# A change to a kernel

A Trainium2 kernel in raw Bass. Each change is traced through the code before it is run; then its result is given, and at the end why.

## The inputs

From the reference program:

~~~python
D_MODEL = 1024
BATCH = 1
SEQ = 1024
DEPTH = 1
CHUNK = 64
MAX_STREAM_CHUNKS = 64
POOL_WINDOWS = (2, 4, 8, 16)
POOL_GROUPS = len(POOL_WINDOWS)
D_POOL = D_MODEL // 2
POOL_GW = D_POOL // POOL_GROUPS
D_CONV = D_MODEL // 2
CONV_WIDTH = 31
N_HEADS = 8
QK_NOPE = 64
QK_ROPE = 32
V_HEAD = 64
Q_LORA = 384
KV_LORA = 256
ROPE_THETA = 10000.0
Q_BLOCK = 128
N_BRANCH = 3
OFF_CONV = D_POOL
OFF_Q = OFF_CONV + 2 * D_CONV
OFF_KV = OFF_Q + Q_LORA
OFF_KR = OFF_KV + KV_LORA
OFF_GATE = OFF_KR + QK_ROPE
D_IN = OFF_GATE + N_BRANCH * D_MODEL
IN_SPLITS = (OFF_CONV, OFF_Q, OFF_KV, OFF_KR, OFF_GATE)
N_EXPERTS = 16
N_GROUPS = 4
EXPERTS_PER_GROUP = N_EXPERTS // N_GROUPS
TOPK_GROUPS = 1
TOP_K = 2
D_EXPERT = 512
MOE_BLOCK = 128
D_PLE = 256
DEEPNORM_ALPHA = (2 * DEPTH) ** 0.25
DEEPNORM_BETA = (8 * DEPTH) ** -0.25
LN_EPS = 1e-5
RMS_EPS = 1e-6
CTX_LEN = 256
GRID_W = 64
ATTN_HEADS = 4
ATTN_HEAD_DIM = 64
ATTN_V_DIM = 2 * ATTN_HEAD_DIM
ATTN_V_W = ATTN_HEADS * ATTN_V_DIM
def setup_inputs(seed=0):
    out = dict(first_inputs(seed))
    for name, value in second_inputs(seed + 1).items():
        if name != "x":
            out[name + "_2"] = value
    return out
def setup_inputs(seed=0):
    import zlib
    import numpy as np
    out = dict(_drawn_inputs(seed))
    spreads = {}
    factors = {'conv_ln_b': 2.713,
     'q_norm_g': 3.519,
     'kv_norm_g': 3.328,
     'norm_post_ffn_2': 4.045,
     'lambda_q2_2': 5.23,
     'lambda_k2_2': 3.92,
     'subln_g_2': 2.773}
    for name, (base, spread) in spreads.items():
        noise = np.random.default_rng([zlib.crc32(name.encode()), seed]).standard_normal(out[name].shape)
        drawn = base * np.exp(spread * noise) if base else spread * noise
        out[name] = jnp.asarray(drawn.astype(out[name].dtype))
    for name, factor in factors.items():
        out[name] = (out[name] * factor).astype(out[name].dtype)
    return out
~~~

## The kernel

This version passes the check below. Parts that the changes do not touch are left out, as marked.

~~~python
from contextlib import ExitStack
import numpy as np
import concourse.bass as bass
from concourse import mybir
F32 = mybir.dt.float32
I32 = mybir.dt.int32
F32R = mybir.dt.float32r
ALU = mybir.AluOpType
ACT = mybir.ActivationFunctionType
AX = mybir.AxisListType.X
P = 128
S = 1024
D = 1024
NT = S // P
ND = D // P
HALF = 512
# ... lines 17 to 19 left out
NH1, NOPE, ROPE, VH = 8, 64, 32, 64
QD = NOPE + ROPE
TAPS = 31
PADZ = 32
PADU = 16
WINDOWS = (2, 4, 8, 16)
NE, NG, EPG = 16, 4, 4
# ... lines 27 to 34 left out
NDN = 4
GATE_W = 3 * ND * P
LAM_INIT = 0.8 - 0.6
BIG = 1e30
COLS = {}
def _columns():
    at = 0
# ... lines 42 to 55 left out
BASE = 2560
UPPER = BASE + 20672
class Chain:
    def __init__(self, eng, sem, start=0):
        self.eng, self.sem, self.start, self.n = eng, sem, start, 0
    def did(self, ins):
        ins.then_inc(self.sem, 1)
        self.n += 1
    def wait(self):
        self.eng.wait_ge(self.sem, self.start + self.n)
    def step(self, ins):
        self.did(ins)
        self.wait()
class Core:
    def __init__(self, nc, ctx, ins, out):
        self.nc, self.ins, self.out = nc, ins, out
        self.regions = {}
        self.loaded = nc.alloc_semaphore("constants_loaded")
# ... lines 74 to 76 left out
        self.ps = ctx.enter_context(nc.psum_tensor("banks", [P, 8, HALF], F32))
    def open_upper(self, ctx, name, dt=F32, first=UPPER, end=ARENA):
        self.regions[first] = end, ctx.enter_context(self.nc.sbuf_tensor(name, [P, end - first], dt))
    def place(self, at, *shape, parts=P, dt=None):
        n = int(np.prod(shape))
        first, end, tensor = 0, UPPER, self.arena
        for x in self.regions:
            if first < x <= at:
                first, (end, tensor) = x, self.regions[x]
        assert at + n <= end, (at, shape)
        v = tensor[0:parts, at - first:at - first + n]
        if dt is not None:
            v = v.bitcast(dt)
        if len(shape) == 2:
            v = v.rearrange("p (a b) -> p a b", a=shape[0])
        elif len(shape) == 3:
            v = v.rearrange("p (a b c) -> p a b c", a=shape[0], b=shape[1])
        return v
    def col(self, name, a=0, b=None):
        at, n = COLS[name]
        return self.arena[:, at + a:at + (n if b is None else b)]
    def semaphore(self, name):
        sem = self.nc.alloc_semaphore(name)
        self.used.append(sem)
        return sem
# ... lines 102 to 129 left out
    got = core.loaded
# ... lines 131 to 152 left out
    for out, turn in ((sin_arg, 0.0), (cos_arg, 0.25)):
        chain.step(v.tensor_scalar(out, ang, float(1 / two_pi), turn, ALU.mult, ALU.add))
        chain.step(v.tensor_scalar(out, out, magic, magic, ALU.add, ALU.subtract))
    for out, turn, tmp in ((sin_arg, 0.0, pos_i.bitcast(F32)), (cos_arg, 0.25, pos_i.bitcast(F32))):
# ... lines 157 to 161 left out
def norm_and_modulation(core, x_at, xhat_dram, hT, at, mod_dram, trig_dram):
    nc, ps = core.nc, core.ps
    sem = lambda n: core.semaphore("n1_" + n)
    loaded = [sem(f"loaded{i}") for i in range(NT)]
    (w_loaded, stats, rstd_done, xhat_done, turned, taken, stored, steps, pool_steps, b_loaded, act_ready,
     done, mod_taken, mod_stored, pos_loaded, trig_args, trig) = map(
# ... lines 168 to 177 left out
    row = core.place(at, HALF)
    bias = core.place(at + HALF, HALF)
# ... lines 180 to 185 left out
    with nc.Block() as block:
# ... lines 187 to 247 left out
        def _(a):
# ... lines 249 to 254 left out
            for b in range(2):
# ... lines 256 to 258 left out
                for k in range(ND):
                    n = ND * b + k
                    a.wait_ge(turned, n + 1)
                    a.activation(hT[:, k, b * HALF:(b + 1) * HALF], ps[:, n % 6, :], ACT.Identity,
                                 bias=core.col("ln_in_b", k, k + 1),
                                 scale=core.col("ln_in_g", k, k + 1)).then_inc(taken, 1)
# ... lines 265 to 271 left out
class Taps:
    def __init__(self, v, core, m, tapped, made=None):
        self.v, self.core, self.z, self.acc, self.tapped = v, core, m["z"], m["acc"], tapped
        self.made = list(made or [0] * 4)
        self.base = list(self.made)
    def one(self, ch):
        v, core, k = self.v, self.core, self.made[ch]
        acc = self.acc[:, ch, :]
        src = self.z[:, ch, k + PADZ - TAPS + 1:k + PADZ - TAPS + 1 + S]
# ... lines 281 to 290 left out
        for _ in range(n):
# ... lines 292 to 299 left out
        for _ in range(SLOT):
# ... lines 301 to 303 left out
def first_projections(core, m):
    nc, ps, hT, u, z, acc, lat = core.nc, core.ps, m["hT"], m["u"], m["z"], m["acc"], m["lat"]
    sem = lambda n: core.semaphore("in_" + n)
    loaded, high_made, low_made, taken = ([sem(f"{n}{i}") for i in range(2)] for n in (
        "w", "high", "low", "taken"))
    done, cleared, h_high, h_low = map(sem, ("done", "cleared", "h_high", "h_low"))
# ... lines 310 to 312 left out
    at = m["split"]
# ... lines 314 to 318 left out
    with nc.Block() as block:
# ... lines 320 to 353 left out
        def _(a):
            def high(k):
                a.activation(rounded(hh[:, k, :]), hT[:, k, :], ACT.Copy).then_inc(h_high, 1)
            def split(i, j):
# ... lines 358 to 360 left out
                a.activation(rounded(fl(wh[j])), fl(w[j]), ACT.Copy).then_inc(high_made[j], 1)
# ... lines 362 to 375 left out
            def keep(i, dst, first, shift, more):
                for j in range(2):
                    a.wait_ge(done, i * 2 + j + 1)
                    core.waited(a)
                    for c in range(2):
                        at = shift + c * HALF
                        t = a.activation(dst[:, bass.ds(i * 2 + (j - 2 * first), 1), at:at + HALF],
                                         ps[:, 2 * j + c:2 * j + c + 1, :], ACT.Copy)
                    t.then_inc(taken[j], 1)
                    if more:
                        split(i + 1, j)
# ... lines 387 to 392 left out
        def _(v):
            def low(k):
                v.wait_ge(h_high, k + 1)
                v.tensor_tensor(rounded(hl[:, k, :]), hT[:, k, :], plain(hh[:, k, :]),
                                ALU.subtract).then_inc(h_low, 1)
            def split(i, j):
                v.wait_ge(high_made[j], i + 1)
                v.tensor_tensor(rounded(fl(wl[j])), fl(w[j]), plain(fl(wh[j])),
                                ALU.subtract).then_inc(low_made[j], 1)
# ... lines 402 to 424 left out
                for j in range(2):
                    if i + 1 < NPAIR:
                        split(i + 1, j)
                    taps.some(SLOT)
# ... lines 429 to 436 stand in the diff
        sp.dma_start(dst, src[bass.ds(h, 1)].rearrange("a r s -> (a r) s")).then_inc(got, 16)
    sp.dma_start(k[NOPE:QD], m["kr"]).then_inc(got, 16)
KSWAP, UQ, QSWAP, UKV, UV, POOLED, UNITS = 0, 1, 7, 9, 13, 17, 21
def evicted(n):
# ... lines 441 to 445 left out
def heads_and_branches(core, m):
    nc, ps, lat, u, acc, vt = core.nc, core.ps, m["lat"], m["u"], m["acc"], m["vt"]
    sem = lambda n: core.semaphore("hb_" + n)
# ... lines 449 to 451 left out
    (uq_loaded, ukv_loaded, pw_loaded, trig_loaded, rows_stored, squared, geared, summed, rooted, inverted, scaled,
     made, turned, levels, pooled, mixed, added, centred, squared_c, var_summed, var_rooted, var_inverted, normed,
     shaped, pool_steps) = map(sem, (
         "uq_loaded", "ukv_loaded", "pw_loaded", "trig_loaded", "rows_stored", "squared", "geared", "summed",
         "rooted", "inverted", "scaled", "made", "turned", "levels", "pooled", "mixed", "added", "centred",
         "squared_c", "var_summed", "var_rooted", "var_inverted", "normed", "shaped", "pool_steps"))
    at = m["free"]
    def take(*shape, parts=P):
        nonlocal at
        n = int(np.prod(shape))
        at += n
# ... lines 463 to 474 stand in the diff
    sent = [*range(UQ, UQ + 4), *range(UKV, UKV + 4)]
    for x, n in enumerate(sent):
        dest[n] = st[x % 2]
    bank = lambda n: 4 + 2 * (n % 2)
    first_taps = taps_made()
    def wait_evicted(eng, n):
        who, count = evicted(n)
        eng.wait_ge(out[who], count)
    with nc.Block() as block:
        @block.sync
        def _(sp):
            sp.dma_start(wuq, core.ins["w_uq_k"]).then_inc(uq_loaded, 16)
            for g in range(P // 16):
                here = slice(16 * g, 16 * g + 16)
                for dst, x in ((sin_t, 1 + g % 2), (cos_t, 0)):
                    sp.dma_start(dst[here].rearrange("f (b n) -> f b n", n=P),
                                 m["trig"][x].rearrange("(b f) n -> f b n", f=16)).then_inc(trig_loaded, 16)
# ... lines 492 to 500 left out
            sp.dma_start(m["kr"], lat[0:ROPE, 5, :]).then_inc(rows_stored, 16)
            store(4)
            store(5)
            for g in range(2):
                sp.wait_ge(turned, g + 2)
# ... lines 506 to 519 stand in the diff
                b = bank(n)
                if n >= 2:
                    wait_evicted(pe, n - 2)
                for c in range(2):
# ... lines 524 to 527 left out
            def sums(b, tiles, ready, first):
                for k, rows in enumerate(tiles):
                    pe.wait_ge(ready, first + k + 1)
                    for c in range(2):
                        t = pe.matmul(ps[:, b + c, :], core.col("ones"), col(rows, c), start=(k == 0),
                                      stop=(k == len(tiles) - 1), skip_group_check=True)
                return t
            unit(KSWAP, 1, lambda k, c: core.col("swap")[0:ROPE, 0:ROPE],
                 lambda k, c: col(lat[0:ROPE, 5, :], c), ROPE)
            sums(0, sq[0:3], squared, 0).then_inc(summed, 1)
            sums(2, sq[3:5], squared, 3).then_inc(summed, 1)
# ... lines 539 to 555 left out
            sums(2, sqc, squared_c, 0).then_inc(var_summed, 1)
# ... lines 557 to 569 left out
        def _(a):
            def evict(n):
                src = ps[:, bank(n):bank(n) + 2, :]
# ... lines 573 to 586 left out
            def root(dst, b, n, eps, done):
                a.activation(halves(dst), ps[:, b:b + 2, :], ACT.Sqrt, bias=core.col(eps),
                             scale=1.0 / n).then_inc(done, 1)
# ... lines 590 to 605 left out
            for k in range(4):
                a.wait_ge(normed, k + 1)
                a.activation(acc[:, k, :], acc[:, k, :], ACT.Silu, bias=core.col("conv_ln_b", k, k + 1),
                             scale=core.col("conv_ln_g", k, k + 1)).then_inc(shaped, 1)
# ... lines 610 to 613 left out
        def _(v):
# ... lines 615 to 626 left out
            def invert(x, ready, count, done):
                v.wait_ge(ready, count)
                v.reciprocal(rs[x], rs[x]).then_inc(done, 1)
# ... lines 630 to 658 left out
            for k in range(4):
                v.wait_ge(centred, k + 1)
                v.tensor_tensor(acc[:, k, :], acc[:, k, :], rs[0], ALU.mult).then_inc(normed, 1)
        @block.gpsimd
        def _(g):
# ... lines 664 to 683 left out
            rope(lat[0:ROPE, 5, :], ksw, ROPE)
            for x in range(2):
                wait_evicted(g, QSWAP + x)
                rope(qraw[x], qsw[x], P)
def latent_attention(core, m):
# ... lines 689 to 720 stand in the diff
                g.tensor_copy(rounded(hh[:, x, :]), hT[:, x, :]).then_inc(h_high, 1)
                g.wait_ge(h_high, x + 1)
                g.tensor_tensor(rounded(hl[:, x, :]), hT[:, x, :], plain(hh[:, x, :]),
# ... lines 724 to 835 stand in the diff
    sem = lambda n: core.semaphore("mg_" + n)
    p_loaded, stored = ([sem(f"{n}{i}") for i in range(2)] for n in ("p", "stored"))
    g_loaded = m["wg_loaded"]
    high_made, low_made, gates_made, gated, made, used, ready, steps = map(sem, (
        "high", "low", "gates_made", "gated", "made", "used", "ready", "steps"))
    GW, PW, NU, NB = GATE_W, 12 * P + 4, 6, 3
    piece = lambda t, b: t[:, b * ND * P:(b + 1) * ND * P]
    hh, hl = m["hh"], m["hl"]
    at = m["split"]
    wh, wl = core.place(at, GW), core.place(at + GW, GW)
    at = m["free"]
# ... lines 847 to 849 left out
    wg = m["wg"]
    NSG = 4
    sg = [core.place(m["hT_at"] + 2 * GW + i * HALF, HALF) for i in range(NSG)]
    last = ND // 2 - 1
    with nc.Block() as block:
        @block.sync
        def _(sp):
# ... lines 857 to 863 stand in the diff
            def store(it, j):
# ... lines 865 to 871 stand in the diff
                    load(it + 1, j)
            store(last, 0)
            store(last, 1)
# ... lines 875 to 877 left out
        def _(pe):
            with pe.Fori(0, ND // 2) as it:
                for j in range(2):
                    n0 = it * (2 * NU) + j * NU
                    for n in range(NU):
                        c, b = n // 3, n % 3
                        if c == 0:
                            pe.wait_ge(low_made, it * (2 * NB) + j * NB + b + 1)
# ... lines 886 to 903 left out
        def _(a):
            def split(it, j):
                a.wait_ge(g_loaded[j], it * 16 + 16)
                for b in range(NB):
                    a.activation(rounded(piece(wh, b)), piece(wg[j], b), ACT.Copy).then_inc(high_made, 1)
            split(0, 0)
            def turn(it, j, nxt):
                n0 = it * (2 * NU) + j * NU
                a.wait_ge(p_loaded[j], it * 16 + 16)
                for n in range(NU):
                    b = n % 3
                    a.wait_ge(gates_made, n0 + n + 1)
                    a.wait_ge(used, n0 + n + 9)
                    a.activation(sg[(n + j * NU) % NSG], ps[:, n, :], ACT.Sigmoid,
                                 bias=wp[j][:, 12 * P + b:12 * P + b + 1]).then_inc(gated, 1)
                if nxt:
                    split(*nxt)
# ... lines 921 to 926 left out
        def _(v):
            v.sem_inc(used, 2 * NU)
            def split(it, j):
                for b in range(NB):
                    v.wait_ge(high_made, it * (2 * NB) + j * NB + b + 1)
                    v.tensor_tensor(rounded(piece(wl, b)), piece(wg[j], b), plain(piece(wh, b)),
                                    ALU.subtract).then_inc(low_made, 1)
            split(0, 0)
            def turn(ch, it, j, nxt):
# ... lines 936 to 967 left out
def flat2(ps, b):
    return ps[:, b:b + 2, :].rearrange("p a b -> p (a b)")
def output_and_norm(core, m):
    nc, ps = core.nc, core.ps
    sem = lambda n: core.semaphore("og_" + n)
# ... lines 973 to 979 left out
    at = m["low"]
# ... lines 981 to 985 left out
    at = m["st_at"]
    st, mv, rstd = core.place(at, 12), core.place(at + 12, 2), core.place(at + 16, 1)
    at = m["split"]
# ... lines 989 to 995 left out
    with nc.Block() as block:
# ... lines 997 to 1042 left out
        def _(pe):
# ... lines 1044 to 1056 left out
            def turn(n):
                pe.wait_ge(h_ready, n + 1)
                if n:
                    pe.wait_ge(moved, n)
                for k in range(ND):
                    t = pe.transpose(ps[:, 2 + k // 4, (k % 4) * P:(k % 4 + 1) * P],
                                     b[f"h{n % 2}"][:, k * P:(k + 1) * P], core.col("ident"))
                t.then_inc(turned, 1)
# ... lines 1065 to 1107 left out
        def _(v):
# ... lines 1109 to 1133 left out
            def keep(n):
                v.wait_ge(routed, n + 1)
                v.tensor_copy(m["logits"][:, n * NE:(n + 1) * NE], ps[:, 4, 0:NE]).then_inc(kept, 1)
# ... lines 1137 to 1160 left out
    nc, ps = core.nc, core.ps
    sem = lambda n: core.semaphore("rt_" + n)
# ... lines 1163 to 1166 left out
    at = m["free"]
    def take(*shape):
        nonlocal at
        n = int(np.prod(shape))
        at += n
        return core.place(at - n, *shape)
    aff, sel, tmp, selm, oh1, oh2, pick, rank = (take(NT, NE) for _ in range(8))
    pair, gs = take(NT * NG), take(NT * NG)
    keep, gtmp = take(NT, NG), take(NT, NG)
    peak, wk, off = take(NT), take(NT, 2), take(NT + 1, NE)
    nb, pend, pstart = take(NE), take(NE), take(NE)
# ... lines 1178 to 1180 left out
    place, lane = take(2 * NT), take(P)
    above, in_block, in_row = take(2 * NT, NBLK + 1), take(2 * NT, NBLK), take(2 * NT, P)
    row, bias, both = take(2, HALF), take(2, HALF), take(ND, 2)
# ... lines 1184 to 1310 left out
def grouped_experts(core, m):
    nc, ps = core.nc, core.ps
    sem = lambda n: core.semaphore("e1_" + n)
    NU, NS, W = 4, 6, 2 * D
    loaded = [sem(f"slab{s}") for s in range(NS)]
    high_made = {True: sem("high_up"), False: sem("high_down")}
    low_made = {True: sem("low_up"), False: sem("low_down")}
# ... lines 1318 to 1323 left out
    at = m["low"]
    def take(*shape, dt=None):
        nonlocal at
        n = int(np.prod(shape))
        at += n
        return core.place(at - n, *shape, dt=dt)
# ... lines 1330 to 1333 left out
    at = UPPER
# ... lines 1335 to 1345 left out
            def load(j, up):
                e = sp.value_load(plan[0:1, bass.ds(j, 1)], min_val=0, max_val=NE - 1)
                need = sp.value_load(plan[0:1, bass.ds(j + NBLK, 1)], min_val=0, max_val=1)
                src = core.ins["exp_up_k"] if up else core.ins["exp_down_k"]
                for s in slabs[up]:
                    c = (s - slabs[up][0]) * W
                    sp.wait_ge(low_made[up], count(up, j, s))
                    core.waited(sp)
                    sp.dma_start(raw[s], src[bass.ds(e, 1), :, c:c + W].rearrange("a p n -> (a p) n"),
                                 cond=need, bounds_check="skip_entire_dma").then_inc(loaded[s], 16)
# ... lines 1356 to 1468 left out
            def step(j, more):
                if more:
                    for s in range(NU - 1):
                        split(j + 1, s)
                silu(j)
                if more:
                    move_x(j + 1)
                    split(j + 1, NU - 1)
                move_h(j)
                if not isinstance(j, int) or j:
                    take_y(j - 1)
                for s in range(NU, NS):
                    split(j, s)
# ... lines 1482 to 1507 left out
            def step(j, more):
                if more:
                    for s in range(NU - 1):
                        split(j + 1, s)
                gate(j)
                if more:
                    move_x(j + 1)
                    split(j + 1, NU - 1)
                move_h(j)
                for s in range(NU, NS):
                    split(j, s)
# ... lines 1519 to 1523 left out
    nc, ps, xnT = core.nc, core.ps, m["xnT"]
    sem = lambda n: core.semaphore("ce_" + n)
# ... lines 1526 to 1538 left out
    at = m["free"]
    def take(*shape, dt=None):
        nonlocal at
        n = int(np.prod(shape))
        if at < UPPER < at + n:
            at = UPPER
        at += n
        return core.place(at - n, *shape, dt=dt)
# ... lines 1547 to 1551 left out
    at = early["rest"]
# ... lines 1553 to 1557 left out
    at = UPPER + 2 * D
# ... lines 1559 to 1562 left out
    at = m["split"]
# ... lines 1564 to 1829 left out
def second_projections(core, m):
    nc, ps, xnT = core.nc, core.ps, m["xnT"]
    sem = lambda n: core.semaphore("p2_" + n)
    loaded, taken = ([sem(f"{n}{i}") for i in range(2)] for n in ("w", "taken"))
    (x_high, x_low, high_made, low_made, done, tables, swapped, sined, cosined, added, gated, steps) = map(sem, (
        "x_high", "x_low", "high", "low", "done", "tables", "swapped", "sined", "cosined", "added", "gated", "steps"))
    w = [core.place(m["free"] + i * D, ND, P) for i in range(2)]
    at = m["split"]
# ... lines 1838 to 1841 left out
    q, k, v1, u, gb = (m[n] for n in ("q", "k", "v", "u2", "gb"))
# ... lines 1843 to 1847 left out
    NU, NR, MIXED, V = len(units), 8, 12, 20
    turned = [dst for _, dst, _ in units[:NR]]
# ... lines 1850 to 1902 left out
            def take(n):
                _, dst, width = units[n]
                if dst is None:
                    return
                j = n % 2
                a.wait_ge(done, n + 1)
                if n == V:
                    a.wait_ge(added, NR)
                    a.wait_ge(gated, 4)
                a.activation(dst, ps[:, 3 * j:3 * j + 3, :].rearrange("p a b -> p (a b)")[:, 0:width], ACT.Copy)\
                 .then_inc(taken[j], 1)
# ... lines 1914 to 1967 left out
    nc, ps = core.nc, core.ps
    q, k, v1, vt = (m[n] for n in ("q", "k", "v", "v2"))
    qa, ql, ka, o = m["qa"], m["ql"], m["ka"], m["o2"]
    sem = lambda n: core.semaphore("da_" + n)
    scored, biased, exped, k_high, k_low, q_high, q_low, q_copied = ([sem(f"{n}{i}") for i in range(2)] for n in (
        "scored", "biased", "exped", "k_high", "k_low", "q_high", "q_low", "q_copied"))
    v_turned, v_moved, k_split, q_split = ([sem(f"{n}{h}") for h in range(NH2)] for n in (
        "v_turned", "v_moved", "k_split", "q_split"))
    combined, turned, moved, summed, kept, steps, gained, squared, normed, pool_steps = map(sem, (
        "combined", "turned", "moved", "summed", "kept", "steps", "gained", "squared", "normed", "pool_steps"))
    e, at_ = m["e2"], m["a2"]
    at = m["free_too"]
    def take(*shape):
        nonlocal at
        n = int(np.prod(shape))
        at += n
        return core.place(at - n, *shape)
    G = NH2 * NT
    nb, den, inv, ratio = take(4), take(4), take(4), take(4)
# ... lines 1987 to 1992 left out
    where = lambda g: (g // NT, g % NT)
# ... lines 1994 to 2049 left out
            def sums(g):
                h, _ = where(g)
                pe.wait_ge(moved, 3 * g + 3)
                for t in range(NK2):
                    own = at_[g % 2][t // 8]
                    ins = pe.matmul(ps[:, 7, 0:P], own[:, t % 8, :], vt[t // 8][:, t % 8, h * P:(h + 1) * P],
                                    start=(t == 0), stop=(t == NK2 - 1), skip_group_check=True)
                ins.then_inc(summed, 1)
# ... lines 2058 to 2090 left out
            def bias(g, i):
                x = 2 * (g % 2) + i
                v.wait_ge(scored[i], g + 1)
                v.tensor_reduce(nb[:, x:x + 1], rows[i], AX, ALU.max, negate=True).then_inc(biased[i], 1)
# ... lines 2095 to 2106 left out
            def keep(g):
                h, i = where(g)
                x = 2 * (g % 2)
                v.wait_ge(summed, g + 1)
                v.tensor_scalar(o[:, h, i * P:(i + 1) * P], ps[:, 7, 0:P], inv[:, x:x + 1], None,
                                ALU.mult).then_inc(kept, 1)
# ... lines 2113 to 2134 left out
            def exp(g, i):
                x = 2 * (g % 2) + i
                a.wait_ge(biased[i], g + 1)
                if g >= 2:
                    if i == 0:
                        a.wait_ge(combined, g - 1)
                    else:
                        a.wait_ge(turned, 3 * (g - 1))
                a.activation(e[g % 2][:, i, :], rows[i], ACT.Exp, bias=nb[:, x:x + 1],
                             accum_out=den[:, x:x + 1]).then_inc(exped[i], 1)
            def move(g, r):
                lo, hi = GROUPS[r]
                a.wait_ge(turned, 3 * g + r + 1)
                if g >= 2:
                    a.wait_ge(summed, g - 1)
                a.activation(at_[g % 2][r // 2][:, lo % 8:lo % 8 + hi - lo, :],
                             ps[:, BANK[r], 0:(hi - lo) * P].rearrange("p (a b) -> p a b", b=P), ACT.Copy)\
                 .then_inc(moved, 1)
# ... lines 2153 to 2213 left out
    nc, ps = core.nc, core.ps
    sem = lambda n: core.semaphore("mo_" + n)
# ... lines 2216 to 2219 left out
     turned, moved, routed, kept, steps, pool_steps, ff_cleared) = map(sem, (
         "zeroed", "staged", "made", "squared", "rooted", "taken", "h_ready",
         "h_squared", "h_rooted", "x_ready", "turned", "moved", "routed", "kept", "steps",
         "pool_steps", "ff_cleared"))
    o_turned, o_moved, router_loaded = map(sem, ("o_turned", "o_moved", "router"))
# ... lines 2225 to 2228 left out
    at = m["split"]
    def take(*shape):
        nonlocal at
        n = int(np.prod(shape))
        at += n
        return core.place(at - n, *shape)
# ... lines 2235 to 2239 left out
    at = UPPER
# ... lines 2241 to 2414 left out
def expert_choice(core, m):
    nc, ps = core.nc, core.ps
    sem = lambda n: core.semaphore("ec_" + n)
    centred, exped, ready, turned, steps, chosen, back, kept, flipped = map(sem, (
        "centred", "exped", "ready", "turned", "steps", "chosen", "back", "kept", "flipped"))
    at = m["free"]
    HT, NP = NT // 2, 2 * NE
    def take(n, parts=P, dt=None):
        nonlocal at
        at += n
        return core.place(at - n, n, parts=parts, dt=dt)
# ... lines 2426 to 2432 left out
    with nc.Block() as block:
# ... lines 2434 to 2438 left out
        def _(v):
# ... lines 2440 to 2451 left out
            for r in range(CAP // 8):
                best, where = val[:, 8 * r:8 * r + 8], idx[:, 8 * r:8 * r + 8]
# ... lines 2454 to 2485 left out
def chosen_experts(core, m):
    nc, ps = core.nc, core.ps
    sem = lambda n: core.semaphore("e2_" + n)
    raw, loaded = m["ring"], m["ring_loaded"]
    (high_made, low_made, used, gathered, x_turned, x_high, x_low, silu_done, h_ready,
     h_turned, h_high, h_low, y_ready, added, h_loaded) = map(sem, (
         "high", "low", "used", "gathered", "x_turned", "x_high", "x_low", "silu_done",
         "h_ready", "h_turned", "h_high", "h_low", "y_ready", "added", "h_loaded"))
    at = m["free"]
    def take(*shape, dt=None):
        nonlocal at
        n = int(np.prod(shape))
        at += n
        return core.place(at - n, *shape, dt=dt)
    x, sg, h, yo = take(D), take(FE2), take(FE2), take(D)
    at = m["split"]
# ... lines 2502 to 2511 left out
    with nc.Block() as block:
        @block.sync
        def _(sp):
            for n, (kind, e, k) in enumerate(slabs):
                if n < RAW:
                    continue
                src = core.ins["gate_up2"][e * ND + k] if kind == "up" else core.ins["down2"][e * NDN + k]
# ... lines 2519 to 2675 left out
def last_residual(core, m):
    nc = core.nc
    sem = lambda n: core.semaphore("lr_" + n)
    loaded = [sem(f"loaded{i}") for i in range(NT)]
    squared, rooted, ready, stored, pool_steps, scaled = map(sem, (
        "squared", "rooted", "ready", "stored", "pool_steps", "scaled"))
    at = m["free"]
# ... lines 2683 to 2687 left out
    with nc.Block() as block:
# ... lines 2689 to 2697 left out
        def _(a):
            for i in range(NT):
# ... lines 2700 to 2702 left out
                a.activation(sq, ff[i], ACT.Square, accum_out=ss[:, i:i + 1]).then_inc(squared, 1)
# ... lines 2704 to 2717 left out
def build(nc, ins, out):
    with ExitStack() as ctx:
        core = Core(nc, ctx, ins, out)
        small = NCOLS
        def keep(*shape, **kw):
            nonlocal small
            n = int(np.prod(shape))
            small += n
            assert small <= BASE, small
            return core.place(small - n, *shape, **kw)
        def at(x):
            return BASE + x
        def run(stage, *args):
            stage(core, *args)
        dram = core.scratch
        m = {
# ... lines 2734 to 2740 stand in the diff
            "logits": keep(P), "weights": keep(2 * NT), "dest": keep(2 * NT, dt=I32),
            "plan": keep(3 * NBLK, dt=I32),
            "slot_token": keep(NBLK, dt=I32), "mod_cols": keep(4 * ND), "tiny": keep(4), "neg_lam": keep(1),
            "logits2": keep(P), "ec_weight": keep(NE), "ec_token": keep(NE, dt=I32),
# ... lines 2745 to 2752 left out
        m["oT"] = core.place(at(12352), 4, S)
        run(load_constants)
        with ExitStack() as own:
            core.open_upper(own, "upper_norm")
            run(norm_and_modulation, at(8192), m["xhat"], m["hT"], UPPER, m["mod"], m["trig"])
        lat_end = at(27008)
# ... lines 2759 to 2778 stand in the diff
        core.open_upper(kind, "upper_split_h", F32R, lat_end, m["free"])
        m["hh"], m["hl"] = core.place(lat_end, ND, S), core.place(lat_end + ND * S, ND, S)
        m["wg"] = [core.place(at(0) + i * GATE_W, GATE_W) for i in range(2)]
# ... lines 2782 to 2787 stand in the diff
        core.open_upper(kind, "upper_split_gates", F32R, m["split"])
        run(merge, m)
        kind.close()
        core.regions = {}
        kind = ExitStack()
        ada_end = at(29056)
        core.open_upper(kind, "upper_output", F32, UPPER, ada_end)
        m["low"], m["split"], m["wr_at"], m["st_at"] = at(0), ada_end, at(20480), at(28864)
        m["ada"] = [core.place(x, ND, HALF) for x in (at(12288), at(16384), UPPER, at(24768))]
# ... lines 2797 to 2799 left out
        core.regions = {UPPER: core.regions[UPPER]}
# ... lines 2801 to 2806 left out
        core.regions = {}
        m["y_stored"] = core.semaphore("y_stored")
        first = at(15364)
        m["early"] = {
# ... lines 2811 to 2816 left out
            "h_loaded": [core.semaphore(f"early_h{i}") for i in range(2)],
            "p_loaded": [core.semaphore(f"early_p{i}") for i in range(2)],
            "gate_loaded": [core.semaphore(f"early_gate{i}") for i in range(4)],
# ... lines 2820 to 2829 left out
        core.regions = {}
# ... lines 2831 to 2926 left out
def kernel(**inputs):
# ... lines 2928 to 2931 left out
    at = {"pool": 0, "a": 512, "gate": 1024, "cq": 1536, "ckv": 1920, "kr": 2176, "gates": 2208}
# ... lines 2933 to 2949 left out
    row = (axis // 64).astype(np.float32)[:, None] * inv
# ... lines 2951 to 2984 left out
    ins = {k: nc.dram_tensor("in_" + k, v.shape, I32 if v.dtype == np.int32 else F32,
                             kind="ExternalInput").ap() for k, v in arrays.items()}
# ... lines 2987 to 2990 left out
~~~

## The check

Each version is built for the chip and then run in the instruction-level simulator with its race detector on. The run must end, and the outputs must be finite and agree with the reference within bounds. A version can fail by a data race, a semaphore race, a deadlock, NaN or inf, wrong values, a read of memory that it has not written, or a refusal by the build. The simulator fills memory that was never written with NaN and refuses most reads of bytes that still belong to an earlier tile.

## Change 1, to the kernel above

~~~diff
--- before.py
+++ after.py
@@ -429,8 +429,8 @@
             assert taps.made == taps_made(), (taps.made, taps_made())
             for ch in range(4):
                 v.wait_ge(tapped[ch], taps.made[ch])
-def load_heads(sp, m, h, j):
-    q, k, got = m["q1"][j], m["k1"][j], m["q_loaded"][j]
+def load_heads(sp, m, h, x, j):
+    q, k, got = m["q1"][x][j], m["k1"][x][j], m["q_loaded"][x][j]
     for dst, src in ((q[0:NOPE], m["qn"].rearrange("t (h r) s -> (t h) r s", h=2)),
                      (q[NOPE:QD], m["qr"].rearrange("t (h r) s -> (t h) r s", h=4)),
                      (k[0:NOPE], m["kn"].rearrange("t (h r) s -> (t h) r s", h=2))):
@@ -463,12 +463,11 @@
         return core.place(at - n, *shape, parts=parts)
     t1, t2 = take(PADU + S), take(PADU + S)
     wp, ksw = take(4, P), take(S, parts=ROPE)
-    qsw = [take(S) for _ in range(2)]
     wuq, wukv = take(3, 6 * P), take(2, 2 * HALF)
     sin_t, cos_t = take(S), take(S)
     st, qraw, more, rs = ([take(S) for _ in range(2)] for _ in range(4))
     sq = [st[0], st[1], qraw[0], more[0], more[1]]
-    sqc = [*more, take(S), take(S)]
+    qsw, sqc = more, [core.place(m["z_at"] + k * S, S) for k in range(4)]
     halves = lambda t: t.rearrange("p (a b) -> p a b", a=2)
     col = lambda t, c: t[:, c * HALF:(c + 1) * HALF]
     dest = {KSWAP: ksw, UQ + 4: qraw[0], UQ + 5: qraw[1], QSWAP: qsw[0], QSWAP + 1: qsw[1]}
@@ -506,14 +505,18 @@
                 sp.dma_start(m["qr"][g], qraw[g]).then_inc(rows_stored, 16)
             store(6)
             store(7)
+            for t in range(4):
+                wait_evicted(sp, UV + t)
+                sp.dma_start(m["v1"][2 * t:2 * t + 2].rearrange("t p n -> p t n"), vt[:, 2 * t:2 * t + 2, :])\
+                  .then_inc(rows_stored, 16)
             sp.wait_ge(made, POOLED)
-            sp.wait_ge(rows_stored, 16 * 3)
+            sp.wait_ge(rows_stored, 16 * 7)
             for q in stored:
                 sp.wait_ge(q, 16 * 4)
             for j in range(2):
-                load_heads(sp, m, j, j)
+                load_heads(sp, m, j, 0, j)
             for j in range(2):
-                sp.wait_ge(m["q_loaded"][j], 16 * 4)
+                sp.wait_ge(m["q_loaded"][0][j], 16 * 4)
         @block.tensor
         def _(pe):
             def unit(n, kk, lhs, rhs, rows=P):
@@ -689,32 +692,32 @@
     nc, ps, vt, oT = core.nc, core.ps, m["vt"], m["oT"]
     sem = lambda n: core.semaphore("at_" + n)
     q_loaded = m["q_loaded"]
-    scored, biased, exped, turned, moved, summed, normed, steps, o_turned, o_moved, h_high, h_low = map(sem, (
-        "scored", "biased", "exped", "turned", "moved", "summed", "normed", "steps", "o_turned",
-        "o_moved", "h_high", "h_low"))
-    q, k = m["q1"], m["k1"]
+    v_loaded = [sem(f"v{t}") for t in range(NT)]
+    scored, biased, exped, normed, turned, moved, summed, kept, steps, h_high, h_low = map(sem, (
+        "scored", "biased", "exped", "normed", "turned", "moved", "summed", "kept", "steps", "h_high", "h_low"))
     at = UPPER + 4 * S
     e = [core.place(at + i * S, S) for i in range(2)]
     tiny = core.place(at + 2 * S, 16)
-    at = m["free"]
-    pt = [core.place(at + i * S, NT, P) for i in range(2)]
-    o = core.place(at + 2 * S, NT, NH1 * VH)
+    pt = [core.place(m["free"] + i * S, NT, P) for i in range(2)]
     hT, hh, hl = m["hT"], m["hh"], m["hl"]
     mx, nb, den, rec = (tiny[:, 4 * i:4 * i + 4] for i in range(4))
     scale = float(QD) ** -0.5
     N = 2 * NT
+    G = N * NH1 // 2
+    where = lambda g: (g // N, g % N // 2, g % 2)
     with nc.Block() as block:
         @block.sync
         def _(sp):
-            with sp.Fori(1, NH1 // 2) as it:
+            for t in range(NT):
+                sp.dma_start(vt[:, t, :], m["v1"][t]).then_inc(v_loaded[t], 16)
+            sp.wait_ge(h_low, ND)
+            for it in range(1, NH1 // 2):
+                if it >= 2:
+                    sp.wait_ge(scored, N * (it - 1))
                 for j in range(2):
-                    sp.wait_ge(scored, it * N + (NT * j + NT))
-                    load_heads(sp, m, it * 2 + j, j)
-            sp.wait_ge(h_low, ND)
-            for j in range(2):
-                sp.dma_start(m["wg"][j], core.ins["merge_w"][j][:, 0:GATE_W]).then_inc(m["wg_loaded"][j], 16)
-            for j in range(2):
-                sp.wait_ge(m["wg_loaded"][j], 16)
+                    load_heads(sp, m, 2 * it + j, it % 2, j)
+            sp.dma_start(m["wg"][0], core.ins["merge_w"][0][:, 0:GATE_W]).then_inc(m["wg_loaded"][0], 16)
+            sp.wait_ge(m["wg_loaded"][0], 16)
         @block.gpsimd
         def _(g):
             for x in range(ND):
@@ -724,112 +727,101 @@
                                 ALU.subtract).then_inc(h_low, 1)
         @block.tensor
         def _(pe):
-            pe.sem_inc(scored, N)
-            pe.sem_inc(turned, 2)
-            pe.sem_inc(summed, 2)
-            with pe.Fori(0, NH1 // 2) as it:
-                def scores(n):
-                    i, j = n % NT, n // NT
-                    if i == 0:
-                        pe.wait_ge(q_loaded[j], it * 64 + 64)
-                    pe.wait_ge(exped, it * N + n + 1)
-                    keys = (i + 1) * P
-                    for c in range(0, keys, HALF):
-                        wd = min(HALF, keys - c)
-                        t = pe.matmul(ps[:, 2 * (n % 2) + c // HALF, 0:wd], q[j][:, i * P:(i + 1) * P],
-                                      k[j][:, c:c + wd], start=True, stop=True)
-                    t.then_inc(scored, 1)
-                def turn(n):
-                    i = n % NT
-                    pe.wait_ge(exped, it * N + n + 3)
-                    pe.wait_ge(moved, it * N + n)
-                    for t in range(i + 1):
-                        ins = pe.transpose(ps[:, 4 + t // 4, (t % 4) * P:(t % 4 + 1) * P],
-                                           e[n % 2][:, t * P:(t + 1) * P], core.col("ident"))
-                    ins.then_inc(turned, 1)
-                def sums(n):
-                    i, j = n % NT, n // NT
-                    pe.wait_ge(moved, it * N + n + 1)
-                    pe.wait_ge(normed, it * N + n + 3)
-                    for t in range(i + 1):
-                        ins = pe.matmul(ps[:, 6 + n % 2, 0:VH], pt[n % 2][:, t, :],
-                                        vt[:, t, bass.ds(it * (2 * VH) + j * VH, VH)],
-                                        start=(t == 0), stop=(t == i))
-                    ins.then_inc(summed, 1)
-                scores(0)
-                scores(1)
-                for n in range(N):
-                    turn(n)
-                    if n + 2 < N:
-                        scores(n + 2)
-                    if n:
-                        sums(n - 1)
-                sums(N - 1)
-            for i in range(NT):
-                pe.wait_ge(normed, NH1 * NT + 4)
-                if i >= 2:
-                    pe.wait_ge(o_moved, i - 1)
-                for t in range(4):
-                    ins = pe.transpose(ps[:, i % 2, t * P:(t + 1) * P], o[:, i, t * P:(t + 1) * P],
-                                       core.col("ident"))
-                ins.then_inc(o_turned, 1)
+            def scores(g):
+                it, i, j = where(g)
+                x = it % 2
+                if i == 0:
+                    pe.wait_ge(q_loaded[x][j], 64 * (it // 2 + 1))
+                if g >= 2:
+                    pe.wait_ge(exped, g - 1)
+                keys = (i + 1) * P
+                for c in range(0, keys, HALF):
+                    wd = min(HALF, keys - c)
+                    t = pe.matmul(ps[:, 2 * j + c // HALF, 0:wd], m["q1"][x][j][:, i * P:(i + 1) * P],
+                                  m["k1"][x][j][:, c:c + wd], start=True, stop=True)
+                t.then_inc(scored, 1)
+            def turn(g):
+                _, i, j = where(g)
+                pe.wait_ge(normed, g + 1)
+                if g:
+                    pe.wait_ge(moved, g)
+                for t in range(i + 1):
+                    ins = pe.transpose(ps[:, 4 + t // 4, (t % 4) * P:(t % 4 + 1) * P],
+                                       e[j][:, t * P:(t + 1) * P], core.col("ident"))
+                ins.then_inc(turned, 1)
+            def sums(x):
+                it, i, _ = where(2 * x)
+                pe.wait_ge(moved, 2 * x + 2)
+                if x >= 2:
+                    pe.wait_ge(kept, x - 1)
+                if it == 0:
+                    pe.wait_ge(v_loaded[i], 16)
+                for t in range(i + 1):
+                    for j in range(2):
+                        h = 2 * it + j
+                        ins = pe.matmul(ps[64 * j:64 * j + 64, 6 + x % 2, 0:P], vt[:, t, h * VH:(h + 1) * VH],
+                                        pt[j][:, t, :], start=(t == 0), stop=(t == i), skip_group_check=True)
+                ins.then_inc(summed, 1)
+            scores(0)
+            scores(1)
+            for g in range(G):
+                turn(g)
+                if g + 2 < G:
+                    scores(g + 2)
+                if g % 2:
+                    sums(g // 2)
         @block.vector
         def _(v):
-            v.sem_inc(normed, 4)
-            per = 3 * N
-            with v.Fori(0, NH1 // 2) as it:
-                c = Chain(v, steps, it * per)
-                def bias(n):
-                    i = n % NT
-                    v.wait_ge(scored, it * N + n + 1 + N)
-                    row = ps[:, 2 * (n % 2):2 * (n % 2) + 2, :].rearrange("p a b -> p (a b)")
-                    c.step(v.memset(row[0:64, i * P + 64:(i + 1) * P], -BIG))
-                    c.step(v.reduce_max(mx[:, n % 2:n % 2 + 1], row[:, 0:(i + 1) * P], AX))
-                    v.tensor_scalar(nb[:, n % 2:n % 2 + 1], mx[:, n % 2:n % 2 + 1], -scale, None,
-                                    ALU.mult).then_inc(biased, 1)
-                def normalise(n):
-                    i, j, x = n % NT, n // NT, n % 4
-                    v.wait_ge(summed, it * N + n + 3)
-                    c.step(v.reciprocal(rec[:, x:x + 1], den[:, x:x + 1]))
-                    v.tensor_scalar(o[:, i, bass.ds(it * (2 * VH) + j * VH, VH)],
-                                    ps[:, 6 + n % 2, 0:VH], rec[:, x:x + 1], None,
-                                    ALU.mult).then_inc(normed, 1)
-                bias(0)
-                bias(1)
-                for n in range(N):
-                    if n + 2 < N:
-                        bias(n + 2)
-                    if n:
-                        normalise(n - 1)
-                normalise(N - 1)
-                assert c.n == per
-            for i in range(NT):
-                v.wait_ge(o_turned, i + 1)
-                v.tensor_copy(oT[:, :, i * P:(i + 1) * P],
-                              ps[:, i % 2, :].rearrange("p (a b) -> p a b", a=4)).then_inc(o_moved, 1)
+            c = Chain(v, steps)
+            def bias(g):
+                _, i, j = where(g)
+                v.wait_ge(scored, g + 1)
+                row = flat2(ps, 2 * j)
+                c.step(v.memset(row[0:64, i * P + 64:(i + 1) * P], -BIG))
+                c.step(v.reduce_max(mx[:, j:j + 1], row[:, 0:(i + 1) * P], AX))
+                v.tensor_scalar(nb[:, j:j + 1], mx[:, j:j + 1], -scale, None, ALU.mult).then_inc(biased, 1)
+            def normalise(g):
+                _, i, j = where(g)
+                v.wait_ge(exped, g + 1)
+                c.step(v.reciprocal(rec[:, j:j + 1], den[:, j:j + 1]))
+                row = e[j][:, 0:(i + 1) * P]
+                v.tensor_scalar(row, row, rec[:, j:j + 1], None, ALU.mult).then_inc(normed, 1)
+            def keep(x):
+                it, i, _ = where(2 * x)
+                v.wait_ge(summed, x + 1)
+                v.tensor_copy(oT[:, it, i * P:(i + 1) * P], ps[:, 6 + x % 2, 0:P]).then_inc(kept, 1)
+            bias(0)
+            bias(1)
+            normalise(0)
+            for g in range(G):
+                if g + 1 < G:
+                    normalise(g + 1)
+                if g + 2 < G:
+                    bias(g + 2)
+                if g % 2 == 0 and g:
+                    keep(g // 2 - 1)
+            keep(G // 2 - 1)
         @block.scalar
         def _(a):
-            a.sem_inc(exped, 2)
-            with a.Fori(0, NH1 // 2) as it:
-                def exp(n):
-                    i = n % NT
-                    a.wait_ge(biased, it * N + n + 1)
-                    a.wait_ge(turned, it * N + n + 1)
-                    a.wait_ge(normed, it * N + n + 1)
-                    row = ps[:, 2 * (n % 2):2 * (n % 2) + 2, :].rearrange("p a b -> p (a b)")
-                    a.activation(e[n % 2][:, 0:(i + 1) * P], row[:, 0:(i + 1) * P], ACT.Exp,
-                                 bias=nb[:, n % 2:n % 2 + 1], scale=scale,
-                                 accum_out=den[:, n % 4:n % 4 + 1]).then_inc(exped, 1)
-                exp(0)
-                for n in range(N):
-                    i = n % NT
-                    if n + 1 < N:
-                        exp(n + 1)
-                    a.wait_ge(turned, it * N + n + 3)
-                    a.wait_ge(summed, it * N + n + 1)
-                    src = ps[:, 4:6, :].rearrange("p a b -> p (a b)")
-                    a.activation(pt[n % 2].rearrange("p a b -> p (a b)")[:, 0:(i + 1) * P],
-                                 src[:, 0:(i + 1) * P], ACT.Copy).then_inc(moved, 1)
+            def exp(g):
+                _, i, j = where(g)
+                a.wait_ge(biased, g + 1)
+                if g >= 2:
+                    a.wait_ge(turned, g - 1)
+                a.activation(e[j][:, 0:(i + 1) * P], flat2(ps, 2 * j)[:, 0:(i + 1) * P], ACT.Exp,
+                             bias=nb[:, j:j + 1], scale=scale, accum_out=den[:, j:j + 1]).then_inc(exped, 1)
+            def move(g):
+                _, i, j = where(g)
+                a.wait_ge(turned, g + 1)
+                if g >= 2:
+                    a.wait_ge(summed, g // 2)
+                a.activation(pt[j].rearrange("p a b -> p (a b)")[:, 0:(i + 1) * P], flat2(ps, 4)[:, 0:(i + 1) * P],
+                             ACT.Copy).then_inc(moved, 1)
+            exp(0)
+            for g in range(G):
+                if g + 1 < G:
+                    exp(g + 1)
+                move(g)
 def merge(core, m):
     nc, ps = core.nc, core.ps
     branch = (m["poolT"], m["acc"], m["oT"])
@@ -857,7 +849,8 @@
             def load(it, j, gates=True):
                 t = it * 2 + j
                 if gates:
-                    sp.wait_ge(low_made, t * NB - NB)
+                    if not isinstance(it, int):
+                        sp.wait_ge(low_made, t * NB - NB)
                     sp.dma_start(wg[j], core.ins["merge_w"][t][:, 0:GW]).then_inc(g_loaded[j], 16)
                 sp.wait_ge(used, it * (2 * NU) + j * NU + 1)
                 sp.dma_start(wp[j], core.ins["merge_w"][t][:, GW:GW + PW]).then_inc(p_loaded[j], 16)
@@ -865,7 +858,7 @@
                 sp.wait_ge(ready, it * 4 + 2 * j + 2)
                 sp.dma_start(m["merged"][it * 2 + j], out[j]).then_inc(stored[j], 16)
             load(0, 0, False)
-            load(0, 1, False)
+            load(0, 1)
             with sp.Fori(0, last) as it:
                 for j in range(2):
                     store(it, j)
@@ -2734,7 +2727,7 @@
             "xhat": dram("xhat", [NT, P, D]), "h1": dram("h1", [NT, P, D]),
             "qn": dram("q_nope", [4, P, S]),
             "qr": dram("q_rope", [2, P, S]), "kn": dram("k_nope", [4, P, S]),
-            "kr": dram("k_rope", [ROPE, S]), "trig": dram("trig", [3, P, P]), "mod": dram("modulation", [2, 6 * D]),
+            "kr": dram("k_rope", [ROPE, S]), "trig": dram("trig", [3, P, P]), "v1": dram("values", [NT, P, HALF]), "mod": dram("modulation", [2, 6 * D]),
             "y1": dram("y1", [NBLK, P, D]),
             "h2": dram("h2", [NT, P, D]), "h3": dram("h3", [NT, P, D]), "xn": dram("xn", [NT, P, D]),
             "ff": dram("ff", [NT, P, D]), "merged": dram("merged", [ND, P, S]),
@@ -2759,20 +2752,21 @@
         kind = ExitStack()
         core.open_upper(kind, "upper_latent", F32, UPPER, lat_end)
         m["lat"] = core.place(UPPER, 6, S)
-        m["w_at"], m["acc_at"] = lat_end, at(16576)
+        m["w_at"], m["acc_at"], m["z_at"] = lat_end, at(16576), at(12352)
         with ExitStack() as own:
             m["split"] = at(29056)
             core.open_upper(own, "upper_tiles", F32, lat_end, m["split"])
             core.open_upper(own, "upper_split_in", F32R, m["split"])
             run(first_projections, m)
         core.regions = {UPPER: core.regions[UPPER]}
-        m["vt"] = core.place(at(12352), NT, HALF)
-        m["q1"] = [core.place(UPPER + i * 2 * S, S, parts=QD) for i in range(2)]
-        m["k1"] = [core.place(UPPER + i * 2 * S + S, S, parts=QD) for i in range(2)]
-        m["q_loaded"] = [core.semaphore(f"heads_q{i}") for i in range(2)]
+        sets = [UPPER, at(4096)]
+        m["q1"] = [[core.place(x + i * 2 * S, S, parts=QD) for i in range(2)] for x in sets]
+        m["k1"] = [[core.place(x + i * 2 * S + S, S, parts=QD) for i in range(2)] for x in sets]
+        m["q_loaded"] = [[core.semaphore(f"heads_q{x}{i}") for i in range(2)] for x in range(2)]
         with ExitStack() as own:
             core.open_upper(own, "upper_heads", F32, lat_end)
             m["free"] = lat_end
+            m["vt"] = core.place(at(45440), NT, HALF)
             run(heads_and_branches, m)
         core.regions = {UPPER: core.regions[UPPER]}
         m["free"] = at(43392)
@@ -2782,6 +2776,7 @@
         m["wg_loaded"] = [core.semaphore(f"gates_w{i}") for i in range(2)]
         with ExitStack() as own:
             core.open_upper(own, "upper_attention", F32, m["free"])
+            m["vt"] = core.place(at(45440), NT, HALF)
             run(latent_attention, m)
         del core.regions[m["free"]]
         m["hT_at"], m["free"], m["split"] = at(0), UPPER, m["free"]
~~~

### Trace

1. Hunks in order.
- `load_heads`: takes a set index `x`; `q1`, `k1`, `q_loaded` become `[x][j]`.
- `heads_and_branches` allocation: `qsw` becomes `more`; `sqc` moves to `z_at + k*S`.
- Its sync tail: four stores `vt` to DRAM `v1`, `rows_stored` wait 48 to 112, loads into set 0.
- `latent_attention` setup and sync: `v_loaded[t]`, reload of `vt`, unrolled head loads, only `wg[0]` preloaded; `o` removed.
- Tensor, vector, scalar: unrolled over G = 64, `where(g)` interleaves j; `e` normalised in place; `sums` writes banks 6/7 in partition halves; `keep` copies to `oT`.
- `merge`: the `low_made` wait is skipped for int `it`; `load(0, 1)` now loads gates.
- `build`: `v1`, `z_at = at(12352)`, sets `[UPPER, at(4096)]`, `vt` at `at(45440)` in both stages.

2. Placement, in floats from BASE. Set 1 covers 4096..8192. `wg[0]` covers 0..3072 and `wg[1]` covers 3072..6144, which overlaps set 1; this fits its load moving to `merge`. `merge` places `sg` at `hT_at + 2*GW` with `hT_at = at(0)`, and `norm_and_modulation` gets `at(8192)` for x. Both point to hT at 0..8192, although the placing line is left out. Set 1 then overlays hT chunks 4..7. `sp.wait_ge(h_low, ND)` precedes the first set 1 load. Each `h_low` increment sits on the `tensor_tensor` that reads `hT[:, x, :]`, which follows `g.wait_ge(h_high, x + 1)`. All reads of hT are therefore done at 8, and that overwrite is ordered.

3. `vt` in `heads_and_branches`. `take` starts at 27008. t1 and t2 take 2080, wp 512, ksw 1024, wuq 2304, wukv 2048, sin and cos 2048, and the four pairs 8192. The total is 18208, ending at 45216, below 45440. `vt` ends at 49536. The old layout with four more S-tiles ended at 49312, so the end grows by 224 floats. ARENA is left out, so the limit cannot be formed. In attention `pt` covers 43392..45440, directly below `vt`, with no overlap.

4. `vt` round trip. Each store waits `wait_evicted(sp, UV + t)` and covers tiles 2t, 2t+1. Four V units over eight tiles match that split; the eviction lines are left out. `rows_stored` receives 1 + 2 + 4 = 7 DMAs, and the wait is for the full 112. The Trainium skill (DMA: Bandwidth & Descriptors) warns that partial counts on a shared semaphore prove nothing; a full total is safe. The reload comes after that wait on the same queue. Each tile has its own `v_loaded[t]`. `sums` at it = 0, i waits `v_loaded[i]`, and tiles below i were waited on by earlier x.

5. Head sets. it = 1 loads set 1, and `scores` waits 64·(0+1). it = 2 loads set 0 after `scored ≥ 16`, when scores 0..15 (all readers of set 0) are done; the wait is 128, on top of the 64 already waited in the earlier stage. it = 3 waits `scored ≥ 32`, then 128 on set 1. No second batch is in flight before the first 64 has been consumed, so the waits are unambiguous.

6. Score banks 2j, 2j+1. `scores(g)` waits `exped ≥ g-1`, meaning exp(g-2) on the same j has finished reading. bias(g-2) precedes that exp through `biased`. `bias(g)` rewrites `nb[j]` only after `scored ≥ g+1`, which follows exp(g-2). The vector access to PSUM ends before exp(g) starts, because of `biased ≥ g+1`.

7. `e`, `den`, `rec`. exp(g) waits `turned ≥ g-1`. turn(g-2) waited `normed ≥ g-1`, so the reciprocal of `den[j]` and the in-place scaling are complete. `normalise(g+2)` rewrites `rec[j]` after `exped ≥ g+3`, which follows that same chain. The step on the reciprocal orders it before the pointer read. turn(g) reads `e[j]` after `normed ≥ g+1`.

8. Banks 4, 5 and `pt`. turn(g) waits `moved ≥ g`, and move(g) waits `turned ≥ g+1`. move(2) writes `pt[0]` after `summed ≥ 1`, which is sums(0). move(3) also waits `summed ≥ 1`, and sums(0) read `pt[1]`. move(63) waits 31, which is sums(30). The write-after-read is closed on every trip.

9. `sums`. The stationary operand is [128, 64], the moving one [128, 128], and the output goes to partitions 0..63 or 64..127. Two groups interleave in one bank, each with `start`. The Trainium skill (PSUM — Partial Sum Buffer) states that `first_mm` clears bits only on the written quadrants and that groups in different quadrants are independent. j = 0 uses quadrants 0-1 and j = 1 uses 2-3; these are column tiles, not row tiles. `kept ≥ x-1` frees the bank from keep(x-2). The result has head 2it on partitions 0..63, which matches the old transposed layout of `oT[:, it, :]`.

10. Deadlock? Tensor order: s0, s1, t0, s2, t1, s3, sums0, t2. Vector order: b0, b1, n0, n1, b2, n2, b3, n3, b4, keep0. Scalar order: e0, e1, m0, e2, m1, e3, m2.
- e1 needs only b1. n1 needs e1. t0 needs n0. m0 needs t0.
- s2 needs e0, b2 needs s2, and e2 needs b2 and t0. n2 follows e2.
- t1 needs n1 and m0; s3 needs e1; b3 follows. m1 needs t1, and sums0 needs m1.
- e3 needs b3 and t1. m2 needs t2 and sums0, and t2 needs n2 and m1.
- sums1 has no `kept` wait; sums2 needs keep0, which vector reaches after b4.
The last trip ends with sums(31) and keep(31). No cycle appears.

11. `merge`. The old `load(0, 1)` with gates would wait `low_made ≥ 0`, so skipping it loses nothing. Inside the Fori `it + 1` is a register value and the wait stays. `g_loaded[1]` still reaches 16 before `split(0, 1)`. The write over set 1 and hT relies on the block boundary after attention.

12. `qsw = more`. `more` is `sq[3:5]`, written by the squaring and read by `sums(2, sq[3:5], squared, 3)`. That call is issued on TensorE after KSWAP, before the QSWAP units. The Trainium skill (TensorE: Matmul & The Clock Gate) states that matmuls complete in program order, so a QSWAP eviction waiting on `made` follows those reads and, through `squared`, the writes. `st` already reuses `sq[0:2]` on the same chain. With `sqc` moved off `more`, nothing else printed writes it while rope reads it.

13. `sqc` at 12352..16448 ends below `acc_at` 16576. z is 4 × 1056 = 4224 floats, exactly filling 12352..16576. Is z still read here? `first_taps = taps_made()` suggests the taps continue in this stage. The old `vt` lay on z too. The `sqc` writes follow the centring of `acc`, which needs every tap finished. The lines that order this are left out.

14. Weighing. No printed line shows a fault. The riskiest new accesses are the set 1 load over hT, closed by `sp.wait_ge(h_low, ND)`, and the interleaved groups in banks 6/7, closed by the quadrant split. The remaining doubt lies in unprinted waits around `sqc` and `qsw`, and in ARENA. The forecast is a pass.

Verdict before the run: it passes the check (chance of passing: 72 in 100).

### Result

The version passed the check. It also gave the right result on a Trainium2 chip.

## Why change 1 passed

A near version read memory that it had not written, or went out of bounds:

~~~text
RuntimeError: Attempt to read data for sbuf tensor upper_attention (id: 13) accessed memory that's potentially conflicting with
  - upper_heads (line 79, 
~~~

From that version to this one:

~~~diff
--- before.py
+++ after.py
@@ -506,6 +506,10 @@
             store(6)
             store(7)
+            for t in range(4):
+                wait_evicted(sp, UV + t)
+                sp.dma_start(m["v1"][2 * t:2 * t + 2].rearrange("t p n -> p t n"), vt[:, 2 * t:2 * t + 2, :])\
+                  .then_inc(rows_stored, 16)
             sp.wait_ge(made, POOLED)
-            sp.wait_ge(rows_stored, 16 * 3)
+            sp.wait_ge(rows_stored, 16 * 7)
             for q in stored:
                 sp.wait_ge(q, 16 * 4)
@@ -689,4 +693,5 @@
     sem = lambda n: core.semaphore("at_" + n)
     q_loaded = m["q_loaded"]
+    v_loaded = [sem(f"v{t}") for t in range(NT)]
     scored, biased, exped, normed, turned, moved, summed, kept, steps, h_high, h_low = map(sem, (
         "scored", "biased", "exped", "normed", "turned", "moved", "summed", "kept", "steps", "h_high", "h_low"))
@@ -704,4 +709,6 @@
         @block.sync
         def _(sp):
+            for t in range(NT):
+                sp.dma_start(vt[:, t, :], m["v1"][t]).then_inc(v_loaded[t], 16)
             sp.wait_ge(h_low, ND)
             for it in range(1, NH1 // 2):
@@ -748,4 +755,6 @@
                 if x >= 2:
                     pe.wait_ge(kept, x - 1)
+                if it == 0:
+                    pe.wait_ge(v_loaded[i], 16)
                 for t in range(i + 1):
                     for j in range(2):
@@ -2719,5 +2728,5 @@
             "qn": dram("q_nope", [4, P, S]),
             "qr": dram("q_rope", [2, P, S]), "kn": dram("k_nope", [4, P, S]),
-            "kr": dram("k_rope", [ROPE, S]), "trig": dram("trig", [3, P, P]), "mod": dram("modulation", [2, 6 * D]),
+            "kr": dram("k_rope", [ROPE, S]), "trig": dram("trig", [3, P, P]), "v1": dram("values", [NT, P, HALF]), "mod": dram("modulation", [2, 6 * D]),
             "y1": dram("y1", [NBLK, P, D]),
             "h2": dram("h2", [NT, P, D]), "h3": dram("h3", [NT, P, D]), "xn": dram("xn", [NT, P, D]),
~~~

The change moves `vt` to `at(45440)`, which lies inside two different tensors in turn. `heads_and_branches` writes it through `upper_heads`, and that tensor is closed when the stage ends. Before `latent_attention` runs, `build` places `vt` again at the same offset, now inside `upper_attention`.

The near version's message names that pair: a read of `upper_attention` that conflicts with `upper_heads`. The message does not name the instruction. The code does: only `pt` and `vt` are placed in `upper_attention`, and `move` writes each part of `pt` before `sums` reads it. The refused read is therefore the `sums` matmul reading `vt[:, t, h * VH:(h + 1) * VH]`, since the near version has no write to `vt` under the new tensor. The rule comes from the check and the message: most reads of bytes that still belong to an earlier tensor are refused, this one among them. Whether the old bytes would have survived on a chip is not run.

This version carries the values through DRAM. Four stores into `m["v1"]`, each after `wait_evicted(sp, UV + t)`, join `kr` and the two `qr` stores: 7 DMAs, waited in full by `sp.wait_ge(rows_stored, 16 * 7)`. The Trainium skill (DMA: Bandwidth & Descriptors) states that a DMA reading what another wrote must wait for its completion semaphore; this wait is that one. Then `sp.dma_start(vt[:, t, :], m["v1"][t])` writes all eight tiles under `upper_attention`. `pe.wait_ge(v_loaded[i], 16)` at `it == 0` orders each first read, with one semaphore per tile.

The trace in hindsight. Step 4 decided it: the stores, the wait for 112, the reload and `v_loaded[i]` are exactly what the near version lacked. The trace did not say why the round trip is needed, namely the change of owner from `upper_heads` to `upper_attention`.

Steps that rested on left-out lines: 2 (placement of `hT`), 3 (ARENA), 4 (eviction of the V units), 11 (the calls of `turn` that lead to `split(0, 1)`), 12 (order of the QSWAP units) and 13 (waits before the `sqc` writes). The result settles that `vt` ending at 49536 fits, and that the detector found no race on `sqc`, `qsw` or set 1. The chip run shows right values from the interleaved groups in banks 6/7.

To carry over. When a buffer is placed again at the same offset under a newly opened SBUF tensor, check that something writes those bytes under the new tensor before the first read. If the data travels through DRAM, check that the reload follows a wait for the full completion count of the stores.
